# A change to a kernel

A Trainium2 kernel in Tile. Each change is traced through the code before it is run; then its result is given, and at the end why.

## The inputs

From the reference program:

~~~python
D_MODEL = 1024
BATCH = 1
SEQ = 512
DEPTH = 1
CTX_LEN = 256
GRID_W = 64
CHUNK = 64
EPS = 1e-6
GLA_HEADS = 4
GLA_DK = D_MODEL // 2
GLA_DV = D_MODEL
GLA_DK_HEAD = GLA_DK // GLA_HEADS
GLA_DV_HEAD = GLA_DV // GLA_HEADS
GLA_RANK = 16
GLA_TAU = 16.0
MLSTM_HEADS = 4
MLSTM_DK = D_MODEL // 2
MLSTM_DV = D_MODEL
MLSTM_DK_HEAD = MLSTM_DK // MLSTM_HEADS
MLSTM_DV_HEAD = MLSTM_DV // MLSTM_HEADS
MLSTM_CONV = 3
D_FF = -(-8 * D_MODEL // (3 * 256)) * 256
IN_SIZES = (GLA_DK, GLA_DK, GLA_DV, GLA_DV, 2 * GLA_RANK,
            MLSTM_DK, MLSTM_DK, MLSTM_DV, MLSTM_DV, 4 * MLSTM_HEADS,
            2 * D_MODEL)
N_IN = sum(IN_SIZES)
kernel_name = 'hybrid_gla_mlstm_prefix_dit_block'
_first_inputs = setup_inputs
_narrow_inputs = setup_inputs
~~~

The reference program's inputs, by name, type and shape:

~~~text
x: float32 [1, 512, 1024]
c: float32 [1, 1024]
ctx: float32 [1, 256, 1024]
c_ctx: float32 [1024]
w_ada: float32 [1, 1024, 6144]
b_ada: float32 [1, 6144]
norm1_g: float32 [1, 1024]
w_in: float32 [1, 1024, 8240]
gla_w_up: float32 [1, 2, 16, 512]
gla_b_dec: float32 [1, 2, 512]
gla_norm_g: float32 [1, 1024]
mlstm_conv_w: float32 [1, 3, 1024]
mlstm_conv_b: float32 [1, 1024]
mlstm_b_gate: float32 [1, 4, 4]
mlstm_norm_g: float32 [1, 1024]
w_br_gla: float32 [1, 1024, 1024]
w_br_mlstm: float32 [1, 1024, 1024]
w_out: float32 [1, 1024, 1024]
norm2_g: float32 [1, 1024]
w_ffn_in: float32 [1, 1024, 5632]
w_ffn_out: float32 [1, 2816, 1024]
final_g: float32 [1024]
~~~

## The kernel

This version passes the check below. Parts that the changes do not touch are left out, as marked.

~~~python
from contextlib import ExitStack
import numpy as np
import concourse.bass as bass
import concourse.tile as tile
from concourse import mybir
from concourse._compat import with_exitstack
F32 = mybir.dt.float32
F32R = mybir.dt.float32r
I32 = mybir.dt.int32
AF = mybir.ActivationFunctionType
ALU = mybir.AluOpType
PSUM = bass.MemoryType.PSUM
P = 128
D = 1024
SEQ = 512
CTX = 256
TOK = CTX + SEQ
NK = D // P
GRID_W = 64
ROWS = SEQ // GRID_W
CH = 128
NCH = TOK // CH
H = 4
DKH = 128
DVH = 256
TAU = 16.0
NFF = 22
EPS = 1e-6
# ... lines 29 to 34 stand in the diff
V_N1 = 48
V_N2 = 56
V_FIN = 64
V_GN = 72
V_MN = 80
V_CW = 88
V_CB = 112
# ... lines 42 to 46 left out
def block_kernel(ctx: ExitStack, tc: tile.TileContext, a, out):
    nc = tc.nc
    vec, act, pool, pe, sync = nc.vector, nc.scalar, nc.gpsimd, nc.tensor, nc.sync
    cst = ctx.enter_context(tc.tile_pool(name="cst", bufs=1))
    wp = ctx.enter_context(tc.tile_pool(name="wp", bufs=1))
    bp = ctx.enter_context(tc.tile_pool(name="bp", bufs=1))
    sp = ctx.enter_context(tc.tile_pool(name="sp", bufs=1))
    pp = ctx.enter_context(tc.tile_pool(name="pp", bufs=1, space=PSUM))
    def blk(name, dt=F32):
        return bp.tile([P, BLK], dt, name=name, tag="blk", bufs=28)
    def mid(name):
        return bp.tile([P, EW], F32, name=name, tag="mid", bufs=8)
    def tmp(name, dt=F32):
        return bp.tile([P, 516], dt, name=name, tag="tmp", bufs=7)
    def psm(name):
        return pp.tile([P, 512], F32, name=name, tag="mm", bufs=4)
    def psx(name):
        return pp.tile([P, 512], F32, name=name, tag="mx", bufs=4)
    def small(name, n, bufs=2):
        return sp.tile([P, n], F32, name=name, tag=name, bufs=bufs)
    def vc(i, n=1):
        return vcol[:, i:i + n]
    def interleave(main, fill, n_fill=1):
        gens = [main, fill]
        while gens:
            for g in list(gens):
                for _ in range(n_fill if g is fill else 1):
                    if next(g, StopIteration) is StopIteration:
                        gens.remove(g)
                        break
    def chain(*gens):
        for g in gens:
            yield from g
    def drain(*gens):
        for g in gens:
            for _ in g:
                pass
    xb, cb = [], []
    for i in range(4):
        t = blk(f"xb{i}")
        sync.dma_start(t[:, :1024], a["x"][:, 2 * i:2 * i + 2, :])
        xb.append(t)
    cc = cst.tile([P, NK, 2], F32, name="cc")
    act.dma_start(cc, a["cc"])
    vcol = cst.tile([P, NV], F32, name="vcol")
# ... lines 92 to 103 stand in the diff
    mnegr = cst.tile([P, 2, P], F32R, name="mnegr")
    sel = cst.tile([P, 8], F32R, name="sel")
    def xk(k):
        return xb[k // 2][:, (k % 2) * 512:(k % 2) * 512 + 512]
    def ck(k):
        return cb[k // 4][:, (k % 4) * 256:(k % 4) * 256 + 256]
    silc = cst.tile([P, NK, 2], F32, name="silc")
    act.activation(silc, cc, AF.Silu)
    def rsqrt(v, n, nm):
        y = small("rs_y" + nm, n)
        t = small("rs_t" + nm, n)
        vec.tensor_scalar(y.bitcast(I32), v.bitcast(I32), 1, None, op0=ALU.logical_shift_right)
        vec.tensor_scalar(y.bitcast(I32), y.bitcast(I32), -1, 0x5F3759DF, op0=ALU.mult, op1=ALU.add)
        for _ in range(3):
            vec.tensor_tensor(t, y, y, op=ALU.mult)
# ... lines 119 to 129 stand in the diff
            pe.matmul(ps[:, 2 * t:2 * t + 2], lhsT=acc[:, t * P:(t + 1) * P], rhs=ones[:, 0:2], start=True, stop=True)
        v = small("msq" + nm, nt)
        vec.tensor_scalar(v, ps.rearrange("p (t two) -> p t two", two=2)[:, :nt, 0], 1.0 / D, EPS,
                          op0=ALU.mult, op1=ALU.add)
        r = rsqrt(v, nt, nm)
        bc = psx("bc" + nm)
        dg = tmp("dg")
        for t in range(nt):
            s = slice(t * P, (t + 1) * P)
# ... lines 139 to 144 stand in the diff
        act.activation(hi, t, AF.Identity, bias=shift)
        vec.scalar_tensor_tensor(lo, t, shift, hi.bitcast(F32), op0=ALU.add, op1=ALU.subtract)
# ... lines 147 to 180 stand in the diff
    def ul(k, s=slice(0, 512)):
        return ub[k][:, slice(s.start + 512, s.stop + 512)]
    def uch(k, s=slice(0, 256)):
        o = (k % 2) * 512
        return ucb[k // 2][:, slice(o + s.start, o + s.stop)]
# ... lines 186 to 226 stand in the diff
    def proj(w, ps, lat=True):
        for k in range(NK):
            if lat:
                mm3(ps, w[0][:, k, :], w[1][:, k, :], uh(k), ul(k), k == 0, k == NK - 1)
            else:
                mm3(ps[:, :256], w[0][:, k, :], w[1][:, k, :], uch(k), ucl(k), k == 0, k == NK - 1)
    def v_loads(wsrc, gq):
        return [wtile(wsrc[gq, i], (P, 2, 512)) for i in range(4)]
    def v_alloc(aug, nm):
        w_ = 257 if aug else 256
        vb = [blk(f"v{nm}{i}") for i in range(3)]
        return [vb[c // 2][:, (c % 2) * 2 * w_:(c % 2 + 1) * 2 * w_].rearrange("p (h d) -> p h d", d=w_)
                for c in range(NCH)]
    def v_proj(ws, v, aug):
        for c in (0, 1, 2, 3, 4, 5):
            ps = psm("ps_v")
            for k in range(NK):
                w = ws[k // 2]
                wh, wl = w[0][:, k % 2, :], w[1][:, k % 2, :]
                if c < 2:
                    s = slice(c * CH, (c + 1) * CH)
                    h_, l_ = uch(k, s), ucl(k, s)
                else:
                    s = slice((c - 2) * CH, (c - 1) * CH)
                    h_, l_ = uh(k, s), ul(k, s)
                pe.matmul(ps, lhsT=h_, rhs=wh, start=(k == 0), stop=False)
                pe.matmul(ps, lhsT=h_, rhs=wl, start=False, stop=False)
                pe.matmul(ps, lhsT=l_, rhs=wh, start=False, stop=(k == NK - 1))
            pv = ps.rearrange("p (h d) -> p h d", d=256)
            act.copy(v[c][:, :, 0:256], pv)
# ... lines 257 to 287 stand in the diff
    def gla_decay(h):
        dhs = (h, 4 + h)
        tz = blk(f"tz{h}")
        tz2 = tmp(f"tz2{h}")
        tzv = {h: ((tz[:, 0:256], 0, 2), (tz[:, 256:768], 2, 6)),
               4 + h: ((tz[:, 768:1024], 0, 2), (tz2[:, 0:512], 2, 6))}
        for dh in dhs:
            e = mid(f"E{dh}")
            ev = e.rearrange("p (c t) -> p c t", t=CH + 1)
            et[dh] = (e, ev)
# ... lines 298 to 304 stand in the diff
                vec.tensor_scalar(ev[:, c0:c1, 0], pv[:, :, 0], 0.0, 0.0, op0=ALU.min, op1=ALU.max)
                vec.tensor_scalar(ev[:, c0:c1, 1:129], pv, bcol, 0.0, op0=ALU.add, op1=ALU.min)
        yield
        act.activation(tz[:, :1024], tz[:, :1024], AF.Exp, scale=-1.0)
        act.activation(tz2[:, :512], tz2[:, :512], AF.Exp, scale=-1.0)
        act.activation(tz[:, :1024], tz[:, :1024], AF.Ln, bias=1.0)
        act.activation(tz2[:, :512], tz2[:, :512], AF.Ln, bias=1.0)
        for dh in dhs:
            e, ev = et[dh]
            for t, c0, c1 in tzv[dh]:
                inc = ev[:, c0:c1, 1:129]
                vec.tensor_tensor(inc, inc, t.rearrange("p (c t) -> p c t", t=CH), op=ALU.subtract)
            vec.tensor_tensor_scan(e, rmask, e, 0.0, op0=ALU.mult, op1=ALU.add)
            vec.tensor_copy(e64[:, dh, :], ev[:, :, 64])
            vec.tensor_tensor(ev, ev, e64[:, dh, :].unsqueeze(2).to_broadcast([P, NCH, 129]), op=ALU.subtract)
            vec.tensor_tensor(gl[:, dh, 0:5], ev[:, 0:5, 128], e64[:, dh, 1:6], op=ALU.add)
            vec.tensor_tensor(gl[:, dh, 5:6], ev[:, 5:6, 128], e64[:, dh, 0:1], op=ALU.add)
        yield
        qt = blk(f"qd{h}")
        for d, dh in enumerate(dhs):
            ev = et[dh][1]
            sg = (1.0 if d == 0 else -1.0) / TAU
            o = 1 - d
            act.activation(gl[:, dh], gl[:, dh], AF.Exp, scale=1.0 / TAU)
            qd[dh] = qt[:, d * 512:(d + 1) * 512].rearrange("p (c t) -> p c t", t=CH)
            act.activation(qd[dh], ev[:, 2:6, o:o + CH], AF.Exp, scale=sg)
            kd[dh] = ev[:, :, o:o + CH]
            act.activation(kd[dh], kd[dh], AF.Exp, scale=-sg)
        yield
    def gla_qk(h):
        if h == 0:
            for d in range(2):
                vec.tensor_tensor(kd[4 * d], kd[4 * d], kb0[:, :TOK].rearrange("p (c t) -> p c t", t=CH), op=ALU.mult)
        else:
            w = wtile(a["wgk"][h])
            pk = psm("ps_k")
            proj(w, pk)
            for d in range(2):
                kk = kd[4 * d + h][:, 2:6]
                vec.tensor_tensor(kk, pk.rearrange("p (c t) -> p c t", t=CH), kk, op=ALU.mult)
            yield
            pkc = psm("ps_kc")
            proj(w, pkc, False)
            for d in range(2):
                kk = kd[4 * d + h][:, 0:2]
                vec.tensor_tensor(kk, pkc[:, :256].rearrange("p (c t) -> p c t", t=CH), kk, op=ALU.mult)
            yield
        w = wtile(a["wgq"][h])
        pq = psm("ps_q")
        proj(w, pq)
        for d in range(2):
            q_ = qd[4 * d + h]
            vec.scalar_tensor_tensor(q_, pq.rearrange("p (c t) -> p c t", t=CH), QSCALE, q_,
                                     op0=ALU.mult, op1=ALU.mult)
        yield
    def cbc(ap, n=NCH):
        return ap.unsqueeze(2).to_broadcast([ap.shape[0], n, CH])
# ... lines 362 to 364 left out
    rrb = blk("rrb", F32R)
    gcol = cst.tile([P, NCH, 8], F32, name="gcol")
    wkc = cst.tile([P, NCH, 8], F32, name="wkc")
    emq = cst.tile([P, 4, 8], F32, name="emq")
    decb = cst.tile([P, 8, NCH], F32, name="decb")
    c6 = cst.tile([64, 6, NCH], F32, name="c6")
    def rev(ap):
        return ap[:, ::-1]
# ... lines 373 to 379 stand in the diff
        vec.tensor_scalar(gi[R, :TOK], gi[R, :TOK], vcol[R, V_BI:V_BI + 1], None, op0=ALU.add)
        act.activation(tf[R, :TOK], tf[R, :TOK], AF.Exp, scale=-1.0)
        act.activation(tf[R, :TOK], tf[R, :TOK], AF.Ln, bias=1.0)
        bsum, lf = tf, gf
        vec.tensor_tensor(lf[R, :TOK], gf[R, :TOK], tf[R, :TOK], op=ALU.subtract)
        yield
        vec.tensor_tensor_scan(bsum[0:32, :TOK], rmf[0:32], lf[0:32, :TOK], 0.0, op0=ALU.mult, op1=ALU.add)
        vec.tensor_tensor_scan(rev(bsum[32:64, :TOK]), rev(rmf[32:64]), rev(lf[32:64, :TOK]), 0.0,
                               op0=ALU.mult, op1=ALU.add)
        rst = blk("rst")
        g = rst[R, :TOK]
        vec.tensor_tensor(g, gi[R, :TOK], bsum[R, :TOK], op=ALU.subtract)
        vec.tensor_scalar(rmf, rmf, -1.0, BIG, op0=ALU.add, op1=ALU.mult)
        gmx = gi
        vec.tensor_tensor_scan(gmx[0:32, :TOK], rmf[0:32], g[0:32], -BIG, op0=ALU.add, op1=ALU.max)
        vec.tensor_tensor_scan(rev(gmx[32:64, :TOK]), rev(rmf[32:64]), rev(rst[32:64, :TOK]), -BIG,
                               op0=ALU.add, op1=ALU.max)
        yield
        bl, gm, mn, mc, gla, dec = (c6[:, i, :] for i in range(6))
        bv = bsum[R, :TOK].rearrange("p (c t) -> p c t", t=CH)
        gv = gmx[R, :TOK].rearrange("p (c t) -> p c t", t=CH)
# ... lines 401 to 413 left out
        vec.tensor_tensor(gla, gm, mc, op=ALU.max)
        vec.tensor_tensor(dec, mc, gla, op=ALU.subtract)
        vec.tensor_tensor(gv, gv, cbc(mc), op=ALU.max)
# ... lines 417 to 425 left out
        raw = blk("rb")
# ... lines 427 to 447 left out
        ps = psx("ps_tq")
        for c in range(4):
            pe.transpose(ps[:, c * 64:(c + 1) * 64], nbg[R, c * CH:(c + 1) * CH], ident[R, R])
        for src, dst in rows8(ps[:, :256].rearrange("p (c r) -> p c r", r=64), 0):
            act.activation(emq[:, :, dst], src, AF.Exp)
        ps = psx("ps_dec")
# ... lines 454 to 465 left out
    def gla_mix(h0, gv, go):
# ... lines 467 to 484 left out
        ts = {dh: blk(f"T{dh}") for h in hs_ for dh in (h, 4 + h)}
        t0 = {h: tmp(f"T0_{h}") for h in hs_}
        prev = {}
# ... lines 488 to 535 left out
        vec.scalar_tensor_tensor(dst, t, scale, dst, op0=ALU.mult, op1=ALU.mult)
# ... lines 537 to 544 left out
        ps = psm("ps_mk")
# ... lines 546 to 548 left out
        ps = psm("ps_mkc")
# ... lines 550 to 556 left out
        ps = psm("ps_mq")
# ... lines 558 to 560 left out
    def mlstm_mix(h0, mv, mo):
        hs_ = (h0, h0 + 1)
        pm, qs = {}, {}
        for h in hs_:
            pss = psx("ps_S")
# ... lines 566 to 589 left out
        def keys(cs, dirs):
# ... lines 591 to 594 left out
            for dd in dirs:
                t = tmp("kw")
                for x in range(2):
                    d = dd if dd is not None else x
                    dst = t[:, :512].rearrange("p (h c t) -> p h c t", h=2, t=P)[:, :, x]
                    src = ps.rearrange("p (h c t) -> p h c t", h=2, t=P)[:, :, x]
# ... lines 601 to 606 left out
        prev, seen = {}, set()
# ... lines 608 to 659 left out
    def gate(wsrc, func, dst, perm):
        w = wtile(wsrc)
        ps = psm("ps_g")
        proj(w, ps)
        if perm:
            act.activation(r3(dst), rowmaj(ps), func)
        else:
            act.activation(dst, ps, func)
    def halves(n, nm):
        bl_ = [blk(f"{nm}{i}") for i in range((n + 1) // 2)]
        return [bl_[i // 2][:, (i % 2) * 512:(i % 2) * 512 + 512] for i in range(n)]
    def to_feat(o_pairs, gate_, v0, nm):
        ys = []
        for j in range(8):
            ps = psx("ps_t" + nm)
            for t in range(4):
                o = (t % 2) * 512 + (j % 4) * P
                pe.transpose(ps[:, t * P:(t + 1) * P], o_pairs[j // 4][t // 2][:, o:o + P], ident)
            y = tmp("yf")[:, :512]
            vec.scalar_tensor_tensor(y, ps, vc(v0 + j), gate_[j], op0=ALU.mult, op1=ALU.mult)
            yb_ = blk(f"y{nm}{j}", F32R)
            split(yb_[:, 0:512], yb_[:, 512:1024], y)
            ys.append((yb_[:, 0:512], yb_[:, 512:1024]))
# ... lines 683 to 696 stand in the diff
        for i, cp in enumerate((act.copy, vec.tensor_copy)):
            s = slice(512 * i, 512 * i + 512)
            cp(t[:, s].rearrange("p (c r) -> p c r", r=ROWS),
               ub[k][:, s].bitcast(F32).rearrange("p (r c) -> p c r", c=GRID_W))
        ucm.append(t)
    ub[:] = ucm
    go.append([blk(f"go1{i}") for i in range(2)])
    interleave(gla_mix(2, gv, go[1]), chain(mlstm_qk(0), mlstm_qk(1)))
    ws = v_loads(a["wmv"], 0)
    mv = v_alloc(True, "m0")
    drain(v_proj(ws, mv, True))
    mo = [[blk(f"mo0{i}") for i in range(2)]]
    interleave(mlstm_mix(0, mv, mo[0]), chain(mlstm_qk(2), mlstm_qk(3)))
    ws = v_loads(a["wmv"], 1)
    mv = v_alloc(True, "m1")
    drain(v_proj(ws, mv, True))
    mo.append([blk(f"mo1{i}") for i in range(2)])
    p3 = halves(8, "p3_")
    def p3_gen():
        for j in range(8):
            gate(a["wp3"][j], AF.Silu, p3[j], True)
            yield
# ... lines 719 to 725 stand in the diff
        for j in range(32):
            wr = blk("wr")[:, :D]
            sync.dma_start(wr, a["wada_b"][:, j, :])
            pool.tensor_tensor(wr, wr, crow, op=ALU.mult)
            act.activation(wr, wr, AF.Identity, accum_out=ada[:, j:j + 1])
            yield
    def mm_tile(w, ps, ys, s=slice(0, 512)):
        for k in range(NK):
            mm3(ps, w[0][:, k, :], w[1][:, k, :], ys[k][0][:, s], ys[k][1][:, s], k == 0, k == NK - 1)
    ya = halves(8, "ya_")
    def branch_a():
        for j in range(8):
            gate(a["wp10"][j], AF.Sigmoid, ya[j], True)
            w = wtile(a["wbg"][j])
            ps = psm("ps_br")
            mm_tile(w, ps, yg)
            vec.tensor_tensor(ya[j], ps, ya[j], op=ALU.mult)
            yield
    interleave(branch_a(), ada_rows(), 4)
    vec.tensor_tensor(ada, ada, vc(V_BADA + 16, 32), op=ALU.add)
    g1c, sh2c, sc2c, g2c = (ada[:, 8 * i:8 * i + 8] for i in range(4))
    a2c = cst.tile([P, 8], F32, name="a2c")
    vec.scalar_tensor_tensor(a2c, sc2c, 1.0, vc(V_N2, 8), op0=ALU.add, op1=ALU.mult)
# ... lines 749 to 752 left out
    yb = []
    for j in range(8):
        pb = tmp("p10b")[:, :512]
        gate(a["wp10"][8 + j], AF.Sigmoid, pb, False)
        w = wtile(a["wbm"][j])
        ps = psm("ps_br")
        mm_tile(w, ps, ym)
        vec.tensor_tensor(pb, ps, pb, op=ALU.mult)
        y = tmp("yf")[:, :512]
        vec.tensor_tensor(r3(y), rowmaj(pb), r3(ya[j]), op=ALU.add)
        t = blk(f"yb{j}", F32R)
# ... lines 764 to 798 stand in the diff
            t = blk(f"h{j}", F32R)
            return t[:, 0:512], t[:, 512:1024]
        if j < 20:
            return [bp.tile([P, EW], F32R, name=f"h{j}_{i}", tag="mid", bufs=8)[:, :512] for i in range(2)]
        return [tmp(f"h{j}_{i}", F32R)[:, :512] for i in range(2)]
    def swiglu(pa, pb, j, s):
        sl = tmp("sl")[:, s]
# ... lines 806 to 827 stand in the diff
        swiglu(pab[0], pab[1], j, slice(0, 512))
    def ffn_out(ps, ws, s):
# ... lines 830 to 853 stand in the diff
    f = np.float32
    def feat(v):
        return np.asarray(v).reshape(-1, P).T
    def tiles(w):
        k, n = w.shape
        return np.ascontiguousarray(w.reshape(k // P, P, n // P, P).transpose(2, 1, 0, 3))
    def vpieces(w):
        return np.ascontiguousarray(w.reshape(4, 2, P, 2, 512).transpose(3, 0, 2, 1, 4))
    w_in = np.asarray(w_in)[0]
    w_ada = np.asarray(w_ada)[0]
    r = {}
    r["x"] = np.ascontiguousarray(np.asarray(x)[0].T.reshape(NK, P, SEQ).transpose(1, 0, 2))
# ... lines 866 to 873 stand in the diff
    gcols = w_in[:, 6176:6192].reshape(D, 4, 4)
    lrg[:, 32:36], lrg[:, 36:40] = gcols[:, 0], gcols[:, 2]
    lrg[:, 64:68], lrg[:, 68:72] = gcols[:, 1], gcols[:, 3]
    r["lrg"] = tiles(lrg)[0]
    r["wgq"] = tiles(w_in[:, 0:512])
    r["wgk"] = tiles(w_in[:, 512:1024])
    r["wgv"] = vpieces(w_in[:, 1024:2048])
    r["wp3"] = tiles(w_in[:, 2048:3072])
    r["wmqk"] = tiles(w_in[:, 3104:4128])
    r["wmv"] = vpieces(w_in[:, 4128:5152])
    r["wp8"] = tiles(w_in[:, 5152:6176])
    r["wp10"] = tiles(w_in[:, 6192:8240])
    wup = np.zeros((3, 2, 16, 2, 4, P), f)
    for d in range(2):
        wup[:, d, :, d] = np.asarray(gla_w_up)[0, d].reshape(16, 4, P)
    r["wup"] = wup.reshape(96, 8, P)
    r["wbg"] = tiles(np.asarray(w_br_gla)[0])
    r["wbm"] = tiles(np.asarray(w_br_mlstm)[0])
    r["wo"] = tiles(np.asarray(w_out)[0])
    wfi = tiles(np.asarray(w_ffn_in)[0]).reshape(2, NFF, P, NK, P)
# ... lines 894 to 905 left out
    v[:, V_BDEC:V_BDEC + 8] = feat(np.asarray(gla_b_dec)[0].reshape(-1))
    bg = np.asarray(mlstm_b_gate)[0]
# ... lines 908 to 911 left out
    r["ident"] = np.eye(P, dtype=f)
    m, l = np.arange(P)[:, None], np.arange(P)[None, :]
    r["mneg"] = np.ascontiguousarray(np.stack([np.where(m <= l, 0, -BIG), np.where(m >= l, 0, -BIG)], 1).astype(f))
    mask = np.ones((P, NCH, CH + 1), f)
    mask[:, :, 0] = 0
    r["rmask"] = mask.reshape(P, EW)
    m2 = np.ones((64, NCH, CH), f)
    m2[:32, :, 0] = 0
    m2[32:, :, CH - 1] = 0
    r["rmask2"] = m2.reshape(64, TOK)
    s = np.zeros((P, 8), f)
    for dh in range(8):
# ... lines 924 to 929 stand in the diff
    from concourse.bass_utils import run_bass_kernel_spmd as _run
    lay = _layout(**inputs)
    nc = _bacc.Bacc("TRN2", target_bir_lowering=False, num_devices=1)
    arrays, aps = {}, {}
    for name, v in lay.items():
        arrays[f"in_{name}"] = v
        aps[name] = nc.dram_tensor(f"in_{name}", v.shape, mybir.dt.from_np(v.dtype), kind="ExternalInput").ap()
    out = nc.dram_tensor("out_0", (P, NK, SEQ), F32, kind="ExternalOutput").ap()
# ... lines 938 to 941 left out
    return np.ascontiguousarray(got.transpose(1, 0, 2).reshape(D, SEQ).T)[None]
~~~

## The check

Each version is built for the chip and then run in the instruction-level simulator with its race detector on. The run must end, and the outputs must be finite and agree with the reference within bounds. A version can fail by a data race, a semaphore race, a deadlock, NaN or inf, wrong values, a read of memory that it has not written, or a refusal by the build. The simulator fills memory that was never written with NaN and refuses most reads of bytes that still belong to an earlier tile. Tile gives a tile its slot at its first write; tiles of one tag take their slots in the order in which the code first writes them, while other ready work may be reordered; a deadlock over slots is found when the kernel is built. The race detector takes semaphore waits and drains, with what follows from them, as order. Queue order serves between TensorE's matmuls and transposes, except in the row-tile case below; on another engine it does not order a compute instruction's write after an earlier compute instruction's read, whatever the distance. It also counts as data races, when nothing orders them, two engines on one PSUM bank and 32-partition quadrant, reads included; two matmuls from different row tiles of one tiling mode into one bank and quadrant; and two Pool instructions in which different Q7 cores both read or both write the same 16 partitions, the cores being counted from each operand's start partition. A wait on an engine's compute instruction covers its earlier compute instructions. Most reads of SBUF or PSUM bytes last written under another tensor's name are refused, padding included.

## Change 1, to the kernel above

~~~diff
--- before.py
+++ after.py
@@ -29,6 +29,9 @@
 BIG = 1e30
 QSCALE = DKH ** -0.5
 BLK = 1032
+NRAW, NHI, NLO = 3, 4, 4
+NWU = 70
+FG = (1,)
 TCARGS = dict(schedule_with_timeline_sim=True)
 EW = NCH * (CH + 1)
 V_BADA = 0
@@ -92,12 +95,10 @@
     act.dma_start(vcol, a["vec"])
     ident = cst.tile([P, P], F32, name="ident")
     act.dma_start(ident, a["ident"])
-    mneg = tmp("mneg")[:, :256].rearrange("p (a b) -> p a b", a=2)
-    act.dma_start(mneg, a["mneg"])
     selw = small("selw", 8, 1)
     act.dma_start(selw, a["sel"])
-    rmask = cst.tile([P, EW], F32, name="rmask")
-    act.dma_start(rmask, a["rmask"])
+    comb = small("comb", 2, 1)
+    act.dma_start(comb[:4, :], a["comb"])
     ones = cst.tile([P, P], F32, name="ones")
     vec.memset(ones, 1.0)
     identr = cst.tile([P, P], F32R, name="identr")
@@ -119,11 +120,11 @@
             vec.scalar_tensor_tensor(t, t, -0.5, v, op0=ALU.mult, op1=ALU.mult)
             vec.scalar_tensor_tensor(y, t, 1.5, y, op0=ALU.add, op1=ALU.mult)
         return y
-    def sumsq_step(acc, ap, k):
+    def sumsq_step(acc, ap, k, eng=vec):
         sq = tmp("sq")[:, :ap.shape[1]] if k else acc
         act.activation(sq, ap, AF.Square)
         if k:
-            vec.tensor_tensor(acc, acc, sq, op=ALU.add)
+            eng.tensor_tensor(acc, acc, sq, op=ALU.add)
     def rms_bcast(acc, nt, nm):
         ps = psx("st" + nm)
         for t in range(nt):
@@ -139,6 +140,26 @@
             vec.tensor_scalar(dg[:, s], ident, r[:, t:t + 1], None, op0=ALU.mult)
             pe.matmul(bc[:, s], lhsT=ones, rhs=dg[:, s], start=True, stop=True)
         return bc
+    def rms_sum(acc, last):
+        st = psx("st")
+        for t in range(2):
+            for i, src in enumerate((acc, last)):
+                pe.matmul(st[:, 2 * t:2 * t + 2], lhsT=src[:, t * P:(t + 1) * P], rhs=ones[:, 0:2],
+                          start=i == 0, stop=i == 1)
+        return st
+    def rms_diag(st):
+        v = small("msqh", 2)
+        vec.tensor_scalar(v, st[:, :4].rearrange("p (t two) -> p t two", two=2)[:, :, 0], 1.0 / D, EPS,
+                          op0=ALU.mult, op1=ALU.add)
+        r = rsqrt(v, 2, "h2")
+        dg = small("dgh", 256, 1)
+        vec.tensor_tensor(dg.rearrange("p (t c) -> p t c", c=P), ident.unsqueeze(1).to_broadcast([P, 2, P]),
+                          r.unsqueeze(2).to_broadcast([P, 2, P]), op=ALU.mult)
+        return dg
+    def rms_bc(dg):
+        bc = psx("bc")
+        pe.matmul(bc[:, :256], lhsT=ones, rhs=dg, start=True, stop=True)
+        return bc[:, :256]
     def modulate(hi, lo, src, bc, scale, shift):
         t = tmp("ut")[:, :src.shape[1]]
         vec.scalar_tensor_tensor(t, src, scale, bc, op0=ALU.mult, op1=ALU.mult)
@@ -147,34 +168,73 @@
     def split(hi, lo, src):
         act.copy(hi, src)
         vec.tensor_tensor(lo, src, hi.bitcast(F32), op=ALU.subtract)
+    def wload(src, shape=(P, NK, P)):
+        raw = wp.tile(list(shape), F32, name="wraw", tag="wraw", bufs=NRAW)
+        sync.dma_start(raw[:, :src.shape[1]], src)
+        return raw, src.shape[1]
+    def wsplit(raw, n):
+        hi = wp.tile(list(raw.shape), F32R, name="whi", tag="whi", bufs=NHI)
+        lo = wp.tile(list(raw.shape), F32R, name="wlo", tag="wlo", bufs=NLO)
+        split(hi[:, :n], lo[:, :n], raw[:, :n])
+        return hi, lo
     def wtile(src, shape=(P, NK, P)):
-        n = shape[1]
-        raw = wp.tile(list(shape), F32, name="wraw", tag="wraw", bufs=2)
-        hi = wp.tile(list(shape), F32R, name="whi", tag="whi", bufs=4)
-        lo = wp.tile(list(shape), F32R, name="wlo", tag="wlo", bufs=4)
-        n = src.shape[1]
-        sync.dma_start(raw[:, :n], src)
-        split(hi[:, :n], lo[:, :n], raw[:, :n])
+        return wsplit(*wload(src, shape))
+    def wtile_blk(src):
+        raw = blk("wraw")[:, :1024].rearrange("p (k c) -> p k c", c=P)
+        sync.dma_start(raw, src)
+        hi = blk("whb", F32R)[:, :1024].rearrange("p (k c) -> p k c", c=P)
+        lo = blk("wlb", F32R)[:, :1024].rearrange("p (k c) -> p k c", c=P)
+        split(hi, lo, raw)
         return hi, lo
     def mm3(ps, wh, wl, xh, xl, first, last):
         pe.matmul(ps, lhsT=wh, rhs=xh, start=first, stop=False)
         pe.matmul(ps, lhsT=wh, rhs=xl, start=False, stop=False)
         pe.matmul(ps, lhsT=wl, rhs=xh, start=False, stop=last)
+    s4 = cst.tile([P, NK, 2, 2], F32, name="s4")
+    scr = cst.tile([P, NK, 4], F32R, name="scr")
+    act.copy(scr[:, :, 0:2], silc)
+    vec.tensor_tensor(scr[:, :, 2:4], silc, scr[:, :, 0:2].bitcast(F32), op=ALU.subtract)
     was = {}
-    def wa_load(k):
-        was[k] = [blk(f"wa{k}_{s}")[:, :1024].rearrange("p (k c) -> p k c", c=P) for s in range(2)]
-        for s in range(2):
-            sync.dma_start(was[k][s], a["wada_a"][k, :, s])
-    s4 = cst.tile([P, NK, 4], F32, name="s4")
-    def ada1(k):
+    def wa_load(g):
+        for c in range(4):
+            was[(g, c)] = blk(f"wa{g}{c}")[:, :1024].rearrange("p (k c) -> p k c", k=2)
+            sync.dma_start(was[(g, c)], a["wada_a"][g, :, 2 * c:2 * c + 2, :])
+    pas = {}
+    def ada1a(g):
         pa = psx("pa")
-        for s in range(2):
-            for j in range(NK):
-                pe.matmul(pa[:, 2 * s:2 * s + 2], lhsT=was[k][s][:, j, :], rhs=silc[:, j, :],
-                          start=(j == 0), stop=(j == NK - 1))
-        vec.tensor_scalar(s4[:, k, 0:2], pa[:, 0:2], vc(V_BADA + k), None, op0=ALU.add)
-        vec.tensor_scalar(s4[:, k, 2:4], pa[:, 2:4], vc(V_BADA + 8 + k), 1.0, op0=ALU.add, op1=ALU.add)
-        vec.tensor_scalar(s4[:, k, 2:4], s4[:, k, 2:4], vc(V_N1 + k), None, op0=ALU.mult)
+        pas[g] = pa
+        if g in FG:
+            for k in range(NK):
+                pe.matmul(pa[:2], lhsT=silc[:, k, :], rhs=was[(g, k // 2)][:, k % 2], start=(k == 0), stop=(k == NK - 1))
+            return
+        for c in range(4):
+            raw = was[(g, c)]
+            tag, n = (("wlo", NLO), ("whi", NHI))[c % 2]
+            lo = wp.tile([P, NK, P], F32R, name="alo", tag=tag, bufs=n).rearrange("p k c -> p (k c)")
+            lo = [lo[:, :512], lo[:, 512:]]
+            hi = [bp.tile([P, EW], F32R, name="ahi", tag="mid", bufs=8)[:, :512] for _ in range(2)]
+            for k in range(2):
+                act.copy(hi[k], raw[:, k])
+            for k in range(2):
+                (pool if g > 0 and c % 2 else vec).tensor_tensor(lo[k], raw[:, k], hi[k].bitcast(F32), op=ALU.subtract)
+                for w in (hi[k], lo[k]):
+                    pe.matmul(pa[:4], lhsT=scr[:, 2 * c + k, :], rhs=w,
+                              start=(c == 0 and k == 0 and w is hi[k]), stop=(c == 3 and k == 1 and w is not hi[k]))
+    def ada1b(g):
+        pa = pas.pop(g)
+        m = 2 if g in FG else 4
+        r4 = tmp("r4")[:m, :512]
+        act.copy(r4, pa[:m])
+        pt = psx("pt")
+        for i in range(4):
+            pe.matmul(pt[:, 2 * i:2 * i + 2], lhsT=r4[:, i * P:(i + 1) * P], rhs=comb[:m, :], start=True, stop=True)
+        for s_ in range(2):
+            vec.tensor_tensor(s4[:, 2 * g:2 * g + 2, s_, :],
+                              pt[:, 4 * s_:4 * s_ + 4].rearrange("p (k n) -> p k n", k=2),
+                              vc(V_BADA + 8 * s_ + 2 * g, 2).unsqueeze(2).to_broadcast([P, 2, 2]), op=ALU.add)
+        vec.scalar_tensor_tensor(s4[:, 2 * g:2 * g + 2, 1, :], s4[:, 2 * g:2 * g + 2, 1, :], 1.0,
+                                 vc(V_N1 + 2 * g, 2).unsqueeze(2).to_broadcast([P, 2, 2]),
+                                 op0=ALU.add, op1=ALU.mult)
     ub, ucb = [], []
     def uh(k, s=slice(0, 512)):
         return ub[k][:, s]
@@ -186,41 +246,90 @@
     def ucl(k, s=slice(0, 256)):
         o = (k % 2) * 512 + 256
         return ucb[k // 2][:, slice(o + s.start, o + s.stop)]
-    wa_load(0)
-    lrg = wtile(a["lrg"])
-    wa_load(1)
-    gk0 = wtile(a["wgk"][0])
     for i in range(2):
         t = blk(f"cb{i}")
         sync.dma_start(t[:, :1024], a["ctx"][:, 4 * i:4 * i + 4, :])
         cb.append(t)
-    for k in range(2, NK):
-        wa_load(k)
+    bcs = blk("bcs")
+    bcx, bcc = bcs[:, 0:512], bcs[:, 512:768]
+    wa_load(0)
+    lrg = wload(a["lrg"])
+    wa_load(1)
+    gk0 = wload(a["wgk"][0])
+    for g in range(2, 4):
+        wa_load(g)
+    wu = psm("wu")
+    for i in range(NWU):
+        pe.matmul(wu[:, :P], lhsT=ones, rhs=ones, start=True, stop=True)
     ax = tmp("accx")[:, :512]
     for k in range(NK):
         sumsq_step(ax, xk(k), k)
-    bcx = rms_bcast(ax, 4, "x")
-    ada1(0)
-    axc = tmp("accc")[:, :256]
-    for k in range(NK):
-        sumsq_step(axc, ck(k), k)
-    bcc = rms_bcast(axc, 2, "c")
-    ada1(1)
+    ada1a(0)
+    with tc.high_priority():
+        sqc = [tmp(f"sqc{i}")[:, :512] for i in range(4)]
+        for i in range(4):
+            act.activation(sqc[i], cb[i // 2][:, (i % 2) * 512:(i % 2) * 512 + 512], AF.Square)
+            if i:
+                vec.tensor_tensor(sqc[0], sqc[0], sqc[i], op=ALU.add)
+        vec.tensor_tensor(sqc[0][:, 0:256], sqc[0][:, 0:256], sqc[0][:, 256:512], op=ALU.add)
+    with tc.high_priority():
+        st = psx("st")
+        for t in range(6):
+            src = ax[:, t * P:(t + 1) * P] if t < 4 else sqc[0][:, (t - 4) * P:(t - 3) * P]
+            pe.matmul(st[:, 2 * t:2 * t + 2], lhsT=src, rhs=ones[:, 0:2], start=True, stop=True)
+        v = small("msq0", 6, 1)
+        vec.tensor_scalar(v, st.rearrange("p (t two) -> p t two", two=2)[:, :6, 0], 1.0 / D, EPS,
+                          op0=ALU.mult, op1=ALU.add)
+        r = rsqrt(v, 6, "0")
+        dgx = tmp("dgx")[:, :512].rearrange("p (t c) -> p t c", c=P)
+        dgc = tmp("dgc")[:, :256].rearrange("p (t c) -> p t c", c=P)
+        for dg, n, o, dst in ((dgx, 4, 0, bcx), (dgc, 2, 4, bcc)):
+            vec.tensor_tensor(dg, ident.unsqueeze(1).to_broadcast([P, n, P]),
+                              r[:, o:o + n].unsqueeze(2).to_broadcast([P, n, P]), op=ALU.mult)
+            ps = psx("bc")
+            pe.matmul(ps[:, :n * P], lhsT=ones, rhs=dg.rearrange("p t c -> p (t c)"), start=True, stop=True)
+            act.copy(dst, ps[:, :n * P])
+    lrg, gk0 = wsplit(*lrg), wsplit(*gk0)
+    ada1b(0)
     ps_lr, ps_lrc = psm("ps_lr"), psm("ps_lrc")
     ps_k0, ps_k0c = psm("ps_k0"), psm("ps_k0c")
-    for k in range(NK):
+    def u_lat(k):
         ub.append(blk(f"u{k}", F32R))
-        if k % 2 == 0:
-            ucb.append(blk(f"uc{k}", F32R))
-        modulate(uh(k), ul(k), xk(k), bcx, s4[:, k, 2:3], s4[:, k, 0:1])
-        modulate(uch(k), ucl(k), ck(k), bcc[:, :256], s4[:, k, 3:4], s4[:, k, 1:2])
-        if k + 2 < NK:
-            ada1(k + 2)
+        modulate(uh(k), ul(k), xk(k), bcx, s4[:, k, 1, 0:1], s4[:, k, 0, 0:1])
+    def g0_lat(k):
         f, l = k == 0, k == NK - 1
         mm3(ps_lr[:96, :], lrg[0][:, k, :96], lrg[1][:, k, :96], uh(k), ul(k), f, l)
         mm3(ps_k0, gk0[0][:, k, :], gk0[1][:, k, :], uh(k), ul(k), f, l)
+    def u_ctx(k):
+        if k % 2 == 0:
+            ucb.append(blk(f"uc{k}", F32R))
+        modulate(uch(k), ucl(k), ck(k), bcc, s4[:, k, 1, 1:2], s4[:, k, 0, 1:2])
+    def g0_ctx(k):
+        f, l = k == 0, k == NK - 1
         mm3(ps_lrc[:96, :256], lrg[0][:, k, :96], lrg[1][:, k, :96], uch(k), ucl(k), f, l)
         mm3(ps_k0c[:, :256], gk0[0][:, k, :], gk0[1][:, k, :], uch(k), ucl(k), f, l)
+    for g in range(4):
+        u_lat(2 * g)
+        u_lat(2 * g + 1)
+        if g < 3:
+            ada1a(g + 1)
+            ada1b(g + 1)
+        g0_lat(2 * g)
+        g0_lat(2 * g + 1)
+        u_ctx(2 * g)
+        u_ctx(2 * g + 1)
+        g0_ctx(2 * g)
+        g0_ctx(2 * g + 1)
+        if g == 2:
+                wupw = blk("wupw")[:, :1024].rearrange("p (k c) -> p k c", c=P)
+                sync.dma_start(wupw[:96], a["wup"])
+                wup = blk("wup", F32R)[:96, :1024].rearrange("p (k c) -> p k c", c=P)
+                act.copy(wup, wupw[:96])
+                vec.tensor_tensor(wup[64:96], wupw[64:96], wup[64:96].bitcast(F32), op=ALU.subtract)
+    mneg = tmp("mneg")[:, :256].rearrange("p (a b) -> p a b", a=2)
+    sync.dma_start(mneg, a["mneg"])
+    rmask = cst.tile([P, EW], F32, name="rmask")
+    sync.dma_start(rmask, a["rmask"])
     act.copy(identr, ident)
     act.copy(mnegr, mneg)
     act.copy(sel, selw)
@@ -257,31 +366,30 @@
             if aug:
                 vec.tensor_scalar(v[c][:, :, 256:257], pv[:, :, 0:1], 1.0, 1.0, op0=ALU.min, op1=ALU.max)
             yield
-    wupw = blk("wupw")[:, :1024].rearrange("p (k c) -> p k c", c=P)
-    act.dma_start(wupw[:96], a["wup"])
-    wup = blk("wup", F32R)[:96, :1024].rearrange("p (k c) -> p k c", c=P)
-    act.copy(wup, wupw[:96])
-    vec.tensor_tensor(wup[64:96], wupw[64:96], wup[64:96].bitcast(F32), op=ALU.subtract)
     lrs = blk("lrs", F32R)
     gi = blk("gi")
     gf = blk("gf")
-    for ps, off, n in ((ps_lrc, 0, 256), (ps_lr, 256, 512)):
+    kb0 = blk("kb0")
+    for ps, off, n in ((ps_lr, 256, 512), (ps_lrc, 0, 256)):
         s = slice(off, off + n)
         act.copy(lrs[0:32, s], ps[0:32, :n])
-        vec.tensor_copy(lrs[64:96, s], ps[0:32, :n])
+        act.copy(lrs[64:96, s], ps[0:32, :n])
         vec.tensor_tensor(lrs[32:64, s], ps[0:32, :n], lrs[0:32, s].bitcast(F32), op=ALU.subtract)
-        for g, r0 in ((gf, 64), (gi, 32)):
-            src = ps[r0:r0 + 32, :n]
-            if n == 512:
-                src = src.rearrange("p (r c) -> p c r", c=GRID_W)
-            for d in range(2):
-                dst = g[32 * d:32 * d + 32, s]
-                if n == 512:
-                    dst = dst.rearrange("p (c r) -> p c r", r=ROWS)
-                (act.copy if d else vec.tensor_copy)(dst, src)
-    kb0 = blk("kb0")
     act.copy(kb0[:, CTX:TOK], ps_k0)
     act.copy(kb0[:, 0:CTX], ps_k0c[:, :256])
+    def gate_rows():
+        for ps, off, n in ((ps_lr, 256, 512), (ps_lrc, 0, 256)):
+            s = slice(off, off + n)
+            for g, r0 in ((gf, 64), (gi, 32)):
+                src = ps[r0:r0 + 32, :n]
+                if n == 512:
+                    src = src.rearrange("p (r c) -> p c r", c=GRID_W)
+                for d in range(2):
+                    dst = g[32 * d:32 * d + 32, s]
+                    if n == 512:
+                        dst = dst.rearrange("p (c r) -> p c r", r=ROWS)
+                    (act.copy if d else vec.tensor_copy)(dst, src)
+        yield
     e64 = cst.tile([P, 8, NCH], F32, name="e64")
     gl = cst.tile([P, 8, NCH], F32, name="gl")
     et, qd, kd = {}, {}, {}
@@ -298,7 +406,7 @@
             bcol = vc(V_BDEC + dh)
             for t, c0, c1 in tzv[dh]:
                 n = (c1 - c0) * CH
-                ps = psm("ps_z")
+                ps = (psx if h < 2 else psm)("ps_z")
                 pe.matmul(ps[:, :n], lhsT=wup[:, dh, :], rhs=lrs[:96, c0 * CH:c1 * CH], start=True, stop=True)
                 act.activation(t, ps[:, :n], AF.Abs, bias=bcol)
                 pv = ps[:, :n].rearrange("p (c t) -> p c t", t=CH)
@@ -373,7 +481,7 @@
     def mlstm_rows():
         R = slice(0, 64)
         rmf = blk("rmf")[R, :TOK]
-        act.dma_start(rmf, a["rmask2"])
+        sync.dma_start(rmf, a["rmask2"])
         tf = blk("tf")
         act.activation(tf[R, :TOK], gf[R, :TOK], AF.Abs, bias=vcol[R, V_BF:V_BF + 1])
         vec.tensor_scalar(gf[R, :TOK], gf[R, :TOK], vcol[R, V_BF:V_BF + 1], 0.0, op0=ALU.add, op1=ALU.min)
@@ -683,14 +791,13 @@
         return ys
     ws = v_loads(a["wgv"], 0)
     gv = v_alloc(False, "g0")
-    drain(gla_decay(0))
-    interleave(v_proj(ws, gv, False), chain(gla_decay(1), mlstm_rows(), gla_decay(2)), 2)
+    interleave(chain(gla_decay(0), gate_rows(), gla_decay(1)), v_proj(ws, gv, False))
     drain(gla_qk(0), gla_qk(1))
     go = [[blk(f"go{p_}{i}") for i in range(2)] for p_ in range(1)]
-    interleave(gla_mix(0, gv, go[0]), chain(gla_qk(2), gla_decay(3), gla_qk(3)))
+    interleave(gla_mix(0, gv, go[0]), chain(gla_decay(2), gla_qk(2), gla_decay(3), gla_qk(3)))
     ws = v_loads(a["wgv"], 1)
     gv = v_alloc(False, "g1")
-    drain(v_proj(ws, gv, False))
+    interleave(v_proj(ws, gv, False), mlstm_rows())
     ucm = []
     for k in range(NK):
         t = blk(f"ucm{k}", F32R)
@@ -719,7 +826,7 @@
     interleave(mlstm_mix(2, mv, mo[1]), p3_gen())
     yg = to_feat(go, p3, V_GN, "g")
     crow = blk("crow")[:, :D]
-    act.dma_start(crow, a["crow"].partition_broadcast(P))
+    sync.dma_start(crow, a["crow"].partition_broadcast(P))
     act.activation(crow, crow, AF.Silu)
     ada = cst.tile([P, 32], F32, name="ada")
     def ada_rows():
@@ -764,35 +871,21 @@
         split(t[:, 0:512], t[:, 512:1024], y)
         yb.append((t[:, 0:512], t[:, 512:1024]))
     A, B = slice(0, 256), slice(256, 512)
-    x1 = []
+    x1, x1t = [], []
     for i in range(4):
         t = blk(f"x1_{i}")
+        x1t.append(t)
         sync.dma_start(t[:, :1024], a["x"][:, 2 * i:2 * i + 2, :])
         x1 += [t[:, 0:512], t[:, 512:1024]]
     def resid(ps, j, s, gcol_):
         vec.scalar_tensor_tensor(x1[j][:, s], ps, gcol_[:, j:j + 1], x1[j][:, s], op0=ALU.mult, op1=ALU.add)
+    wff = [wtile_blk(a["wfi"][i]) for i in range(4)]
     for j in range(4):
         w = wtile(a["wo"][j])
         ps = psm("ps_wo")
         mm_tile(w, ps, yb)
         resid(ps, j, slice(0, 512), g1c)
     ww = [wtile(a["wo"][j]) for j in range(4, 8)]
-    u2 = []
-    for s in (A, B):
-        acc = tmp("acc2")[:, :256]
-        for j in range(4):
-            sumsq_step(acc, x1[j][:, s], j)
-        for j in range(4, 8):
-            ps = psm("ps_wo")
-            mm_tile(ww[j - 4], ps[:, :256], yb, s)
-            resid(ps[:, :256], j, s, g1c)
-            sumsq_step(acc, x1[j][:, s], j)
-        bc2 = rms_bcast(acc, 2, "c")
-        for k in range(NK):
-            if s is A:
-                t = blk(f"u2_{k}", F32R)
-                u2.append((t[:, 0:512], t[:, 512:1024]))
-            modulate(u2[k][0][:, s], u2[k][1][:, s], x1[k][:, s], bc2[:, :256], a2c[:, k:k + 1], sh2c[:, k:k + 1])
     hs = []
     def h_alloc(j):
         if j < 16:
@@ -806,22 +899,91 @@
         act.activation(sl, pa, AF.Silu)
         vec.tensor_tensor(sl, sl, pb, op=ALU.mult)
         split(hs[j][0][:, s], hs[j][1][:, s], sl)
-    ww = [wtile(a["wfi"][i]) for i in range(4)]
-    for s in (A, B):
+    junk = small("junk", 1, 1)
+    act.activation(junk, ones[:, 0:1], AF.Silu)
+    u2 = []
+    MAN = {mybir.EngineType.PE, mybir.EngineType.DVE, mybir.EngineType.Activation}
+    def wo_half(j, s, acc, k0=0, k1=NK, ps=None):
+        ps = ps if ps is not None else psm("ps_wo")
+        for k in range(k0, k1):
+            mm3(ps[:, :256], ww[j - 4][0][:, k, :], ww[j - 4][1][:, k, :], yb[k][0][:, s], yb[k][1][:, s],
+                k == 0, k == NK - 1)
+        if k1 == NK:
+            resid(ps[:, :256], j, s, g1c)
+            sq = tmp("sq")[:, :256]
+            act.activation(sq, x1[j][:, s], AF.Square)
+            if j < 7:
+                vec.tensor_tensor(acc, acc, sq, op=ALU.add)
+            return sq
+        return ps
+    def mod2_t(k, s, bc):
+        t = tmp("ut")[:, :256]
+        vec.scalar_tensor_tensor(t, x1[k][:, s], a2c[:, k:k + 1], bc, op0=ALU.mult, op1=ALU.mult)
+        act.activation(u2[k][0][:, s], t, AF.Identity, bias=sh2c[:, k:k + 1])
+        return t
+    def mod2_lo(k, s, t):
+        vec.scalar_tensor_tensor(u2[k][1][:, s], t, sh2c[:, k:k + 1], u2[k][0][:, s].bitcast(F32),
+                                 op0=ALU.add, op1=ALU.subtract)
+    def mod2(s, bc):
+        prev = []
+        for k in range(NK):
+            prev.append((k, s, mod2_t(k, s, bc)))
+            if k >= 2:
+                mod2_lo(*prev.pop(0))
+            yield
+        for q in prev:
+            mod2_lo(*q)
+        yield
+    def steps(g, n):
+        for _ in range(n):
+            next(g, None)
+    def ff_k(pss, ts, k, s):
+        for ps, w in zip(pss, ts):
+            mm3(ps[:, :256], w[0][:, k, :], w[1][:, k, :], u2[k][0][:, s], u2[k][1][:, s], k == 0, k == NK - 1)
+    for k in range(NK):
+        t = blk(f"u2_{k}", F32R)
+        u2.append((t[:, 0:512], t[:, 512:1024]))
+    accs = [tmp(f"acc2{i}")[:, :256] for i in range(2)]
+    for i, s in enumerate((A, B)):
+        for j in range(4):
+            sumsq_step(accs[i], x1[j][:, s], j)
+    with tc.manual_schedule(engines=MAN):
+        for j in range(4, 8):
+            last = wo_half(j, A, accs[0])
+        ps = wo_half(4, B, accs[1], 0, 3)
+        st = rms_sum(accs[0], last)
+        dg = rms_diag(st)
+        wo_half(4, B, accs[1], 3, NK, ps)
+        wo_half(5, B, accs[1])
+        m = mod2(A, rms_bc(dg))
+        steps(m, 4)
+        wo_half(6, B, accs[1])
+        steps(m, 1)
+        last = wo_half(7, B, accs[1])
+        drain(m)
+        pss = [psm("ps_f") for _ in range(4)]
+        ff_k(pss, wff, 0, A)
+        st = rms_sum(accs[1], last)
+        dg = rms_diag(st)
+        for k in range(1, 4):
+            ff_k(pss, wff, k, A)
+        drain(mod2(B, rms_bc(dg)))
+        for k in range(4, NK):
+            ff_k(pss, wff, k, A)
+        hs += [h_alloc(0), h_alloc(1)]
         for j in range(2):
-            if s is A:
-                hs.append(h_alloc(j))
-            pab = []
-            for i in range(2):
-                ps = psm("ps_f")
-                mm_tile(ww[2 * j + i], ps[:, :256], u2, s)
-                pab.append(ps[:, :256])
-            swiglu(pab[0], pab[1], j, s)
+            swiglu(pss[2 * j][:, :256], pss[2 * j + 1][:, :256], j, A)
+        wnext = [wtile(a["wfi"][i]) for i in range(4, 8)]
+        for j, pf in enumerate((psx, psm)):
+            pss = [pf("ps_f") for _ in range(2)]
+            for k in range(NK):
+                ff_k(pss, wff[2 * j:2 * j + 2], k, B)
+            swiglu(pss[0][:, :256], pss[1][:, :256], j, B)
     for j in range(2, NFF):
         hs.append(h_alloc(j))
         pab = []
         for i in range(2):
-            w = wtile(a["wfi"][2 * j + i])
+            w = wnext.pop(0) if wnext else wtile(a["wfi"][2 * j + i])
             ps = psm("ps_f")
             mm_tile(w, ps, u2)
             pab.append(ps)
@@ -830,24 +992,46 @@
         for k in range(NFF):
             w = ws[k // 8]
             mm3(ps, w[0][:, k % 8, :], w[1][:, k % 8, :], hs[k][0][:, s], hs[k][1][:, s], k == 0, k == NFF - 1)
+    acc3 = blk("acc3")[:, :512]
     for j in range(8):
         ws = [wtile(a["wfo"][j, :, k0:k0 + n, :]) for k0, n in ((0, 8), (8, 8), (16, 6))]
         if j < 7:
             ps = psm("ps_fo")
             ffn_out(ps, ws, slice(0, 512))
             resid(ps, j, slice(0, 512), g2c)
-    for s in (A, B):
-        acc = tmp("acc3")[:, :256]
-        for j in range(7):
-            sumsq_step(acc, x1[j][:, s], j)
+            sq = blk("sq3")[:, :512] if j else acc3
+            act.activation(sq, x1[j], AF.Square)
+            if j:
+                vec.tensor_tensor(acc3, acc3, sq, op=ALU.add)
+            vec.tensor_scalar(x1[j], x1[j], vc(V_FIN + j), None, op0=ALU.mult)
+    def fo7(ps, s, k0, k1):
+        for k in range(k0, k1):
+            w = ws[k // 8]
+            mm3(ps[:, :256], w[0][:, k % 8, :], w[1][:, k % 8, :], hs[k][0][:, s], hs[k][1][:, s], k == 0, k == NFF - 1)
+        if k1 == NFF:
+            resid(ps[:, :256], 7, s, g2c)
+            last = blk("sq3")[:, :256]
+            act.activation(last, x1[7][:, s], AF.Square)
+            return last
+    def fin(s, bc):
+        vec.tensor_scalar(x1[7][:, s], x1[7][:, s], vc(V_FIN + 7), None, op0=ALU.mult)
+        for i in range(4):
+            o = x1t[i][:, :1024].rearrange("p (k t) -> p k t", k=2)[:, :, s]
+            vec.tensor_tensor(o, o, bc.unsqueeze(1).to_broadcast([P, 2, 256]), op=ALU.mult)
+            (sync if i % 2 else act).dma_start(out[:, 2 * i:2 * i + 2, s], o)
+    with tc.manual_schedule(engines=MAN):
         ps = psm("ps_fo")
-        ffn_out(ps[:, :256], ws, s)
-        resid(ps[:, :256], 7, s, g2c)
-        sumsq_step(acc, x1[7][:, s], 7)
-        bc3 = rms_bcast(acc, 2, "c")
-        for k in range(NK):
-            vec.scalar_tensor_tensor(x1[k][:, s], x1[k][:, s], vc(V_FIN + k), bc3[:, :256], op0=ALU.mult, op1=ALU.mult)
-            (sync if k % 2 else act).dma_start(out[:, k, s], x1[k][:, s])
+        last = fo7(ps, A, 0, NFF)
+        ps = psm("ps_fo")
+        fo7(ps, B, 0, 4)
+        st = rms_sum(acc3[:, A], last)
+        dg = rms_diag(st)
+        fo7(ps, B, 4, 14)
+        bc = rms_bc(dg)
+        fin(A, bc)
+        last = fo7(ps, B, 14, NFF)
+        bc = rms_bc(rms_diag(rms_sum(acc3[:, B], last)))
+        fin(B, bc)
 def _layout(x, c, ctx, c_ctx, w_ada, b_ada, norm1_g, w_in, gla_w_up, gla_b_dec, gla_norm_g,
             mlstm_conv_w, mlstm_conv_b, mlstm_b_gate, mlstm_norm_g, w_br_gla, w_br_mlstm, w_out,
             norm2_g, w_ffn_in, w_ffn_out, final_g):
@@ -866,8 +1050,8 @@
     r["ctx"] = np.ascontiguousarray(np.asarray(ctx)[0].T.reshape(NK, P, CTX).transpose(1, 0, 2))
     r["cc"] = np.ascontiguousarray(np.stack([feat(np.asarray(c)[0]), feat(c_ctx)], axis=-1))
     r["crow"] = np.ascontiguousarray(np.asarray(c)[0])
-    wa = tiles(w_ada[:, :2048]).reshape(2, 8, P, NK, P)
-    r["wada_a"] = np.ascontiguousarray(wa.transpose(1, 2, 0, 3, 4))
+    wa = w_ada[:, :2048].reshape(NK, P, 2, 4, 256)
+    r["wada_a"] = np.ascontiguousarray(wa.transpose(3, 1, 0, 2, 4)).reshape(4, P, NK, 512)
     r["wada_b"] = np.ascontiguousarray(w_ada[:, 2048:].T.reshape(32, P, D).transpose(1, 0, 2))
     lrg = np.zeros((D, P), f)
     lrg[:, 0:32] = w_in[:, 3072:3104]
@@ -924,6 +1108,7 @@
         row = (dh // 4) * 32 + dh
         s[row, dh], s[64 + row, dh] = 1, 1
     r["sel"] = s
+    r["comb"] = np.array([[1, 0], [0, 1], [1, 0], [0, 1]], f)
     return r
 def kernel(**inputs):
     import concourse.bacc as _bacc
~~~

### Trace

1. The hunks in order.
 - Constants: `NRAW, NHI, NLO`, `NWU`, `FG`.
 - Loads: `mneg` and `rmask` move later; `comb` is new.
 - `rms_sum`, `rms_diag`, `rms_bc` (tag `mx`, small tile `dgh`).
 - `wload`, `wsplit`, `wtile_blk` (tags `wraw`, `whi`, `wlo`, `blk`).
 - The first ada product becomes row-form: `scr`, `ada1a`, `ada1b`, `s4` as [P,8,2,2].
 - Prologue: 16 `wa` blocks, `bcs`, warm-up `wu`, joint norms, `wup` load.
 - `gate_rows` split off; `ps_z` on `mx` for `h < 2`; `mlstm_rows` moved.
 - Tail: `wff`, `mod2`, manual order, `fo7`, `fin`.
 - Host: `wada_a` layout and `comb`.

2. Ada values. Host columns are `reshape(NK, P, 2, 4, 256)`, transposed to (g, P, NK, s, 256), so the 512 columns of group g are s*256+c. In `ada1b`, i=0..3 gives s=i//2 and k=2g+i%2. `pt[:, 4*s_:4*s_+4]` viewed as (k n) matches `s4[:, 2*g:2*g+2, s_, :]`. Bias columns `V_BADA + 8*s_ + 2*g` match the former 0+k and 8+k. The scale becomes (x+1)*N1, as before. The first, middle and last g all fit.

3. Do the four rows of `pa` add up rightly? `scr[:, :, 0:2]` holds the rounded part and 2:4 the remainder; each meets both hi and lo of the weight. `comb` rows [1,0],[0,1],[1,0],[0,1] fold rows 0+2 and 1+3. For g=1 in `FG`, two fp32 rows and `comb[:2]` suffice. `start` is true only at c=0,k=0,hi and `stop` only at c=3,k=1,lo, since `w is hi[k]` compares the very object iterated. Only rows 0..m-1 of `r4` are read, and they are written by `act.copy(r4, pa[:m])`. DMA writes `comb[:4, :]`, which covers the reads.

4. Prologue `blk` slots (28). First writes: xb 4, cb 2, wa 16, `bcs` 1, so 23. u0, u1 and uc0 make 26; u2, u3 make 28; uc2 is the 29th. By then `ada1a(0)` and `ada1a(1)` have finished eight `wa` blocks, and neither needs a `blk` slot. The count never blocks itself.

5. Other prologue tags. `mx`: pa0, st, bc, bc fill four; pt0 takes st's slot once `v` is read. `mm`: wu, then four ps tiles; wu is released after its last matmul and never read. `whi`/`wlo`: two each from `ada1a(0)`, two each for lrg and gk0; groups 2 and 3 reuse the first two. `mid`: eight `ahi` per group outside `FG`, each ended by its subtraction and its matmul. `tmp`: accx, four sqc, dgx, dgc are seven.

6. Norm sums. `sqc[i]` covers two ctx blocks of 256; four added, then halves added, gives all eight. `st` has six completed single-matmul groups in one bank, so a later `start` clearing bits harms nothing: the Trainium skill says it clears bits, not data.

7. `gate_rows` now follows `gla_decay(0)`, so `ps_lr` and `ps_lrc` hold two `mm` slots longer. `ps_v` has the two slots that the `kb0` copies release, and `ps_z` for h<2 uses `mx`. `gf` and `gi` are written there before `mlstm_rows` reads them.

8. Could `gi` and `gf`, now alive through `gla_mix(0)`, exhaust `blk`? At `gla_decay(3)`, of the tiles printed: ub 8, ucb 4, wup, lrs, gv 3, qd0 to qd2 3, go 2, T 4, gi and gf 2: 28. `tz3` is at least the 29th if every one is live at once. `tz3` itself is consumed without the mix, and its matmuls free `lrs` and `wup` before `qd3`. If go or T is not yet written, a slot may be free; if they are, the v block of context chunks 0 and 1 may be done. The body of `gla_mix` is left out, so this stays a tight count, with no printed cycle.

9. `mlstm_rows` beside the second `v_proj`: ub 8, ucb 4, qd 2, go 2, gv 3, gi, gf, rmf, tf, rst, nbg, rrb, rb make 27. The earlier placement held about 28, so pressure falls.

10. Tail `blk`: yb 8, x1 4, wff 8 and u2 8 make exactly 28 once the four raw blocks are split. h0 waits for yb, whose last reads (`wo_half(7, B)`) precede the `ff_k` that leads to it in PE order. Later x1 4, u2 8 and h 16 make 28, with wff finished at j=1. `acc3` and `sq3` come after u2 is free.

11. Manual order. `rms_bc(dg)` is evaluated when `mod2` is called, so `dgh` (one slot) is read before the next `rms_diag` writes it. `mod2` holds at most three `ut`, plus accs and `sq`, below seven. The four `ps_f` need the `ps_wo` slots, released by `resid` earlier in DVE order. B's `ps_f` uses two `mx` and two `mm` slots, free after bc and `swiglu` A. `fo7` B spans k 0..4, 4..14, 14..22 with one start and one stop.

12. Final values. Squares are taken before the `V_FIN` multiply, for j<7 in the loop and for j=7 inside `fo7`; `fin` scales x1[7] then multiplies by bc. `o` is [P,2,256] and matches `out[:, 2*i:2*i+2, s]`. The multiply has one PSUM input, within the Trainium skill's limit for VectorE.

13. SBUF, before padding: blk 115584, mid 24768, tmp 14448, wraw 12288, whi and wlo 32768 total 199856 bytes. Printed constants are about 8 KiB and `dgh` 1 KiB, near 209400 against about 212992. Some tiles are unprinted, so the exact total cannot be formed; it appears to fit.

14. Pool's subtraction writes whole [P,512] SBUF operands from partition 0, so every core keeps its own partitions; no PSUM operand is involved.

15. Weighing: no certain fault was found. The riskiest new access is `tz3`'s slot in step 8, relieved by its own consumption and by `lrs` and `wup` ending there; space in step 13 is next. The forecast is a pass, with deadlock the leading alternative.

Verdict before the run: it passes the check (chance of passing: 70 in 100).

### Result

The version passed the check.

## Why change 1 passed

A near version deadlocked:

~~~text
DeadlockException: Deadlock detected!
Tile wlo_711 (needed by I-713, InstTensorTensor from kernel.py::170) is waiting for a slot of tag 'wlo' (without tag= or offset=, a tile's tag is its name) of pool 'wp' (bufs=3); all of that tag's slots are held by wlo_693, wlo_699, wlo_705.
Tile wraw_1234 (needed by I-1235, InstDMACopy from kernel.py::173) is waiting for a slot of tag 'wraw' (without tag= or offset=, a tile's tag is its name) of pool 'wp' (bufs=4); all of that tag's slots are held by wraw_1014, wraw_1074, wraw_708, wraw_981.
[cut]
~~~

From that version to this one:

~~~diff
--- before.py
+++ after.py
@@ -30,5 +30,5 @@
 QSCALE = DKH ** -0.5
 BLK = 1032
-NRAW, NHI, NLO = 4, 4, 3
+NRAW, NHI, NLO = 3, 4, 4
 NWU = 70
 FG = (1,)
@@ -210,5 +210,7 @@
         for c in range(4):
             raw = was[(g, c)]
-            lo = [bp.tile([P, EW], F32R, name="alo", tag="mid", bufs=8)[:, :512] for _ in range(2)]
+            tag, n = (("wlo", NLO), ("whi", NHI))[c % 2]
+            lo = wp.tile([P, NK, P], F32R, name="alo", tag=tag, bufs=n).rearrange("p k c -> p (k c)")
+            lo = [lo[:, :512], lo[:, 512:]]
             hi = [bp.tile([P, EW], F32R, name="ahi", tag="mid", bufs=8)[:, :512] for _ in range(2)]
             for k in range(2):
~~~

The riskiest place is the pair of slot counts in `NRAW, NHI, NLO = 3, 4, 4`. `v_loads` makes four `wtile`s, and every chunk of `v_proj` reads all of them through `w = ws[k // 2]`, so all four `hi` and all four `lo` tiles live until chunk 5. Four slots hold them.

With `NLO` at 3 the message shows wlo_711 waiting while wlo_693, wlo_699 and wlo_705 hold the tag. The spacing of six fits four consecutive `wtile` calls (raw, DMA, hi, lo, copy, subtract), likely `ws = v_loads(a["wgv"], 0)`. Even the first chunk needs the fourth tile at `k` 6, and no holder frees before chunk 5. wraw_708, likely the raw tile of that fourth call, cannot be split; with three other held raws it fills all four `wraw` slots, so wraw_1234 waits too. The extra raw slot could not help.

The rule, that a slot stays held until its tile's last reader, is not stated in the check; the holders that the message lists fit it. The kernel before the change had `bufs=4` on `wlo`. Raw and lo tiles are both 4096 bytes per partition, so the exchange leaves the sum unchanged. The build found the deadlock, so nothing reached a chip.

The trace in hindsight. The trace never tested the decisive count: step 5 follows `whi` and `wlo` through the prologue only, and no step counts the four live pairs that `v_loads` hands to `v_proj`. Its pass is right, but that risk was left open.

Recounted, step 4's 23, 26 and 28, step 8's 28 of the tiles printed, step 9's 27, step 10's 28 and step 13's 199856 bytes before padding stand. Step 8 rests on the left-out body of `gla_mix`, and step 13 on constants partly unprinted; the pass settles for the build that `tz3` gets a slot and that the space fits. Step 9's "about 28" for the old placement is an estimate that nothing tests.

To carry over. When a change sets the slot counts of a tag, compare each count with the largest list of tiles of that tag that one consumer reads to its end, here the four from `v_loads`, for hi and lo separately.
